# A change to a kernel

A Trainium2 kernel in raw Bass. Each change is traced through the code before it is run; then its result is given, and at the end why.

## The inputs

From the reference program:

~~~python
D_MODEL = 1024
BATCH = 1
SEQ = 256
DEPTH = 2
D_MIX = D_MODEL
HG_HEADS = 4
HG_DK = 64
HG_DV = 64
HG_QK = HG_HEADS * HG_DK
HG_W = HG_HEADS * HG_DV
GD_HEADS = 4
GD_DK = 128
GD_DV = 128
GD_QK = GD_HEADS * GD_DK
GD_W = GD_HEADS * GD_DV
RG_W = D_MIX - HG_W - GD_W
RG_BLOCKS = 4
RG_BD = RG_W // RG_BLOCKS
RG_C = 8.0
CONV_W = 4
D_FF = 2816
CHUNK = 64
EPS = 1e-6
SPLIT_SIZES = (HG_QK, HG_QK, HG_W, HG_W, GD_QK, GD_QK, GD_W, GD_W, GD_HEADS, GD_HEADS, RG_W, RG_W)
SPLIT_POINTS = tuple(int(p) for p in np.cumsum(SPLIT_SIZES)[:-1])
N_IN = int(sum(SPLIT_SIZES))
DEPTH_2 = 1
PLE_DIM = 256
RET_HEADS = 4
RET_QK_DIM = 256
RET_V_DIM = 512
RET_CHUNK = 128
RET_ROPE_BASE = 10000.0
DIL_GROUPS = ((128, 1), (512, 4), (2048, 16))
DIL_SLOTS = 8
DIL_HEAD_DIM = 64
DIL_BLOCK = 128
ROPE_THETA = 500000.0
ROPE_DIM = DIL_HEAD_DIM // 4
D_FF_2 = 4 * D_MODEL
RET_QK_W = RET_HEADS * RET_QK_DIM
RET_V_W = RET_HEADS * RET_V_DIM
DIL_HEADS = len(DIL_GROUPS) * DIL_SLOTS
def setup_inputs(seed=0):
    out = dict(first_inputs(seed))
    for name, value in second_inputs(seed + 1).items():
        if name != "x":
            out[name + "_2"] = value
    return out
def setup_inputs(seed=0):
    import zlib
    import numpy as np
    out = dict(_drawn_inputs(seed))
    spreads = {}
    factors = {'hg_norm_w': 4.696,
     'gd_norm_w': 3.373,
     'rg_br': 6.645,
     'rg_bi': 4.56,
     'norm_ffn2': 3.65,
     'b_gate_2': 8.0,
     'g_post_mix_2': 4.082,
     'g_pre_mlp_2': 12.963,
     'g_post_mlp_2': 19.656,
     'g_pre_ple_2': 33.549,
     'b_ple_gate_2': 64.0,
     'g_post_ple_2': 25.806}
    for name, (base, spread) in spreads.items():
        noise = np.random.default_rng([zlib.crc32(name.encode()), seed]).standard_normal(out[name].shape)
        drawn = base * np.exp(spread * noise) if base else spread * noise
        out[name] = jnp.asarray(drawn.astype(out[name].dtype))
    for name, factor in factors.items():
        out[name] = (out[name] * factor).astype(out[name].dtype)
    return out
~~~

## The kernel

This version passes the check below. Parts that the changes do not touch are left out, as marked.

~~~python
from contextlib import ExitStack
import numpy as np
import concourse.bass as bass
from concourse import mybir
ALU = mybir.AluOpType
ACT = mybir.ActivationFunctionType
AX = mybir.AxisListType
F32 = mybir.dt.float32
F32R = mybir.dt.float32r
I32 = mybir.dt.int32
P = 128
T = 256
NT = T // P
D = 1024
KD = D // P
# ... lines 16 to 18 left out
PANEL = KD * PC
# ... lines 20 to 23 left out
HP = P // 2
# ... lines 25 to 27 left out
DIL_G, DIL_S, DIL_D = 3, 8, 64
DIL_HALF = DIL_D // 4 // 2
RAW_SLOTS, SPLIT_SLOTS, OP_SLOTS = 3, 2, 4
AHEAD = ("gd_ss", "spread", "rg_scan", "hg_prep")
EARLY = 2
# ... lines 33 to 89 left out
def build(nc, ap, out, stop_at=None):
    ctx = ExitStack()
    with ctx:
# ... lines 93 to 95 left out
        def sem(name):
            if name not in sems:
                sems[name] = ctx.enter_context(nc.semaphore(name))
            return sems[name]
        raw = sb("raw", [P, RAW_SLOTS, PANEL])
        w_hi = sb("w_hi", [P, SPLIT_SLOTS, PANEL], F32R)
        w_lo = sb("w_lo", [P, SPLIT_SLOTS, PANEL], F32R)
        u_hi = sb("u_hi", [P, KD, T], F32R)
        u_lo = sb("u_lo", [P, KD, T], F32R)
        op_hi = sb("op_hi", [P, OP_SLOTS, 2 * T], F32R)
        op_lo = sb("op_lo", [P, OP_SLOTS, 2 * T], F32R)
        x = sb("x", [P, KD, T])
        u32 = sb("u32", [P, KD, T])
        sq = sb("sq", [P, KD, T])
# ... lines 110 to 112 left out
        cols = sb("cols", [P, NCOL])
# ... lines 114 to 120 left out
        acc = ctx.enter_context(nc.psum_tensor("acc", [P, KD * T], F32))
# ... lines 122 to 127 left out
        def c(name, i=0, n=1, rows=P):
            o = COL_AT[name] + i
            return cols[0:rows, o:o + n]
# ... lines 131 to 135 left out
        def view(at, *shape):
            n = int(np.prod(shape))
            v = arena[:, at:at + n]
# ... lines 139 to 182 left out
        halves = [slice(0, HP), slice(HP, P)]
        def gained_chunk(t, n_ops, b):
            return t[:, (n_ops + b) % OP_SLOTS, :].rearrange("p (a t) -> p a t", t=T)
# ... lines 186 to 204 left out
        ya = view(13568, KD, T)
# ... lines 206 to 209 left out
        sga = view(0, KD, T)
        yb = view(2048, KD, T)
        gate_t = view(2048, KD, T)
# ... lines 213 to 218 left out
        schedule, panels, ops = [], [], []
        bank_users = []
        n_col = n_act = n_dve = n_row = 0
        count = {"norm": 0, "fill": 0, "x": 0, "normed": 0, "group": 0}
# ... lines 223 to 225 left out
        def panel(src, kt, ncols, kind, xop, ready, **more):
            nonlocal n_col, n_act, n_dve, n_row
            r = dict(p=len(panels), src=src, kt=kt, nc=ncols, kind=kind, xop=xop, ready=ready, **more)
            if kind != "row" and early[0]:
                n_scaled[0] += 1
                r.update(xop=g_op(early[1]["ops"]), ready=[], gained=count["fill"] if early[0] == EARLY else None, scaled=n_scaled[0],
                         norm=count["norm"], fill=early[1], half=EARLY - early[0])
# ... lines 233 to 245 left out
            panels.append(r)
            schedule.append(("panel", r))
            return r
        def wide(w, c0, ready, dst):
            nonlocal n_col, n_act
            for half in range(2):
                get = (lambda kk, half=half: u_op(4 * half + kk))
                r = dict(p=len(panels), src=w[:, 4 * half:4 * half + 4, c0:c0 + 2 * PC], kt=KD // 2, nc=2 * PC, kind="W",
                         xop=get, ready=ready, half=half, c=n_col, by="act", dst=dst)
                panels.append(r)
                schedule.append(("panel", r))
            for m in range(NT):
                n_act += 1
                bank_users.append(("act", n_act))
                n_col += 1
            r["n"] = n_act
            return r
        def step(name, **more):
            schedule.append((name, dict(panel=len(panels), nx=count["x"], op=len(ops), **more)))
        def g_op(n_ops):
            def get(kk):
                return tuple(gained_chunk(t, n_ops, kk // 2)[:, kk % 2, :] for t in (op_hi, op_lo))
            return get
        def u_op(kk):
            return u_hi[:, kk, :], u_lo[:, kk, :]
        def fill(**more):
            count["fill"] += 1
# ... lines 273 to 285 stand in the diff
            count["x"] += 1
            step("x_update", kind=kind, group=count["group"], **more)
            if kind in ("half", "whole"):
                acc_reader[0] = ("x_updated", 4 * count["x"])
            if kind == "post":
                count["normed"] += 1
                acc_reader[0] = ("acc_normed", count["normed"])
        def operand(src, ready):
            r = dict(r=len(ops), src=src, ready=ready)
            ops.append(r)
            return r
        def op_tiles(r):
            def get(kk):
                s = r["r"] % OP_SLOTS
                return op_hi[:, s, T * kk:T * kk + T], op_lo[:, s, T * kk:T * kk + T]
            return get
        def kpn(w):
            return w.rearrange("(k p) n -> p k n", p=P)
        def row_gemm_panel(w, i, r, first, last, base=None):
            if r is not None:
                ready = [("op_ready", r["r"] + 1)]
                r["panel"] = len(panels)
                get = op_tiles(r)
            else:
                ready = base[0]
                get = (lambda kk, i=i: base[1](2 * i + kk))
            if first and acc_reader[0]:
                ready = ready + [acc_reader[0]]
            panel(kpn(w)[:, 2 * i:2 * i + 2, :], 2, D, "row", get, ready, first=first, last=last)
            if last:
                count["group"] += 1
        def ffn(layer, gain, gate, up, down):
            f = pre_norm(gain, KD * layer)
            n = D_FF // PC
            todo = None
            for i in range(n):
                g = panel(kpn(gate)[:, :, i * PC:(i + 1) * PC], KD, PC, "A", u_op, [("u_ready", 4 * f)],
                          by="act", evac=("silu_h", len(ops)))
                if (layer, i, gain) == (0, 1, "norm_ffn1"):
                    step("setup")
                if (layer, i, gain) == (0, 2, "norm_ffn1"):
                    step("setup_rest")
                if i:
                    step("op_lo", r=todo)
                u = panel(kpn(up)[:, :, i * PC:(i + 1) * PC], KD, PC, "A", u_op, [], by="dve",
# ... lines 331 to 334 left out
                step("op_hi", r=r)
                todo = r
            step("op_lo", r=todo)
            row_gemm_panel(down, n - 1, todo, n == 1, True)
            x_update("half")
        def mixer(l):
            f = pre_norm("norm_mix", KD * l)
            w = kpn(ap["w_in"][l])
            ready = [("u_ready", 4 * f)]
            def cp(c0, n, kind, evac, by="act"):
                return panel(w[:, :, c0:c0 + n], KD, n, kind, u_op, ready, by=by, evac=evac)["n"]
            def y_operand(i, ready):
                r = operand(u32[:, 2 * i:2 * i + 2, :].rearrange("p a b -> p (a b)"), [ready])
                step("op_hi", r=r)
                step("op_lo", r=r)
# ... lines 350 to 409 left out
            x_update("whole")
# ... lines 411 to 420 left out
        def second_block():
            n = norm_sum("x")
            x_update("final", norm=n)
# ... lines 424 to 428 left out
            def cp(c0, kind, evac):
                return panel(w[:, :, c0:c0 + PC], KD, PC, kind, u_op, ready, by="act", evac=evac)["n"]
# ... lines 431 to 447 left out
            for h in range(RET_H):
# ... lines 449 to 456 left out
                for i in range(2):
                    r = operand(ry[h % 2][:, 2 * i:2 * i + 2, :].rearrange("p a b -> p (a b)"), [("ret_y_ready", h + 1)])
                    step("op_hi", r=r)
                    step("op_lo", r=r)
# ... lines 461 to 481 left out
            for i in range(4):
                r = panel(w[:, :, 10752 + i * PC:10752 + (i + 1) * PC], KD, PC, "A", u_op, [], by="act",
# ... lines 484 to 488 left out
            for i in range(2):
                r = operand(u32[:, 2 * i:2 * i + 2, :].rearrange("p a b -> p (a b)"), [("dil_ot", i + 1)])
                step("op_hi", r=r)
                step("op_lo", r=r)
# ... lines 493 to 499 left out
            for i in range(4):
                e = cp(11776 + i * PC, "A", ("gate_bias", sga[:, 2 * i:2 * i + 2, :], "b_gate_2", KD + 2 * i, None))
                step("mixed", i=i, evac=e, dil_op=rs_dil)
                r = operand(u32[:, 2 * i:2 * i + 2, :].rearrange("p a b -> p (a b)"), [("mixed_ready", i + 1)])
                step("op_hi", r=r)
                step("op_lo", r=r)
# ... lines 506 to 508 left out
            n = norm_sum("acc")
            x_update("post", norm=n, gain="g_post_mix_2")
# ... lines 511 to 515 left out
            for i in range(16):
                panel(kpn(ap["w_up_2"][0])[:, :, i * PC:(i + 1) * PC], KD, PC, "A", u_op,
                      [("u_ready", 4 * f)], by="act", evac=("relu", len(ops)))
                step("relu2", r=len(ops), evac=n_act)
                if i == 1:
                    step("op_hi", r=todo)
                    step("op_lo", r=todo)
                if i:
                    row_gemm_panel(ap["w_down_2"][0], i - 1, todo, i == 1, False)
                r = operand(hid[:, len(ops) % 2, :], [("hid_ready", i + 1)] + [("panel_used", len(panels) + 1)] * (i == 0))
                todo = r
                if i:
                    step("op_hi", r=r)
                    step("op_lo", r=r)
            row_gemm_panel(ap["w_down_2"][0], 15, todo, False, True)
            p_op = operand(p32.rearrange("p a b -> p (a b)"), [("p_loaded", 16)])
            step("op_hi", r=p_op)
            step("op_lo", r=p_op)
            n = norm_sum("acc")
            x_update("post", norm=n, gain="g_post_mlp_2")
# ... lines 536 to 539 left out
            for i in range(4):
                e = panel(kpn(ap["w_ple_gate_2"][0])[:, :, i * PC:(i + 1) * PC], KD, PC, "A", u_op,
# ... lines 542 to 544 left out
            n = norm_sum("gated")
            x_update("post_gated", norm=n, gain="g_post_ple_2")
        if stop_at in (None, "first", "mix2", "mlp2"):
            second_block()
        for i, (what, r) in enumerate(schedule):
            if what == "x_update":
                r["gained"] = next((w for w, _ in schedule[i + 1:] if w in ("gained", "norm_sum")), None) == "gained"
        n_x, n_panels = count["x"], len(panels)
        def split_view(t, r):
            return t[:, r["p"] % SPLIT_SLOTS, 0:r["kt"] * r["nc"]]
# ... lines 555 to 557 left out
        def bank_done(eng, r, b):
            if b < 3:
                eng.wait_ge(sem("acc_bank"), 3 * (r["group"] - 1) + b + 1)
# ... lines 561 to 570 left out
        def angles(eng, link, ang, turns, o, part, shift_turns, shift):
# ... lines 572 to 575 left out
            link(ts(turns, turns, magic, None, ALU.subtract))
# ... lines 577 to 587 left out
        def _(sp):
            for b in range(4):
                sp.dma_start(x[:, 2 * b:2 * b + 2, :], ap["x_t"][:, 2 * b:2 * b + 2, :]).then_inc(sem(f"x_loaded{b}"), 16)
                if b == 0:
                    sp.dma_start(cols[:, :], ap["columns"]).then_inc(sem("cols_loaded"), 16)
            for what, r in schedule:
                if what == "panel":
                    p = r["p"]
                    if p == RAW_SLOTS:
                        sp.dma_start(cst[:, :], ap["constants"]).then_inc(sem("cst_loaded"), 16)
                        sp.dma_start(rg_w[:, :], ap["rg_w"]).then_inc(sem("rg_w_loaded"), 16)
                    if p >= RAW_SLOTS:
                        sp.wait_ge(sem("w_hi_ready"), p - RAW_SLOTS + 1)
                        sp.wait_ge(sem("w_lo_ready"), p - RAW_SLOTS + 1)
                    dst = raw[:, p % RAW_SLOTS, 0:r["kt"] * r["nc"]].rearrange("p (k n) -> p k n", k=r["kt"])
                    sp.dma_start(dst, r["src"]).then_inc(sem(f"raw_loaded{p % RAW_SLOTS}"), 16)
# ... lines 604 to 607 left out
        def _(pool):
# ... lines 609 to 641 left out
            def rope(r):
# ... lines 643 to 646 left out
                for i in range(2):
# ... lines 648 to 653 left out
                    tt(x1, x1, b, ALU.subtract)
# ... lines 655 to 675 left out
        def _(pe):
            def mm(o, a, b, start=True, stop=True):
                return pe.matmul(o, a, b, start=start, stop=stop, skip_group_check=True)
            def gemm(r):
# ... lines 680 to 683 left out
                u_ready = dict(r["ready"]).get("u_ready")
                if r["kind"] not in ("row", "W") and r["c"] >= 3:
                    col_bank_free(pe, r["c"] - 3)
                pe.wait_ge(sem("w_hi_ready"), p + 1)
                pe.wait_ge(sem("w_lo_ready"), p + 1)
                wh = split_view(w_hi, r).rearrange("p (k n) -> p k n", k=r["kt"])
                wl = split_view(w_lo, r).rearrange("p (k n) -> p k n", k=r["kt"])
                if r["kind"] == "row":
                    order = [(kk, m) for kk in range(r["kt"]) for m in range(KD)]
                    if r["last"]:
                        order = [(kk, m) for b in range(4) for kk in range(r["kt"]) for m in (2 * b, 2 * b + 1)]
                    for kk, m in order:
                        xh, xl = r["xop"](kk)
                        o = acc[:, T * m:T * m + T]
                        m_ = slice(P * m, P * m + P)
# ... lines 699 to 701 left out
                        if r["last"] and kk == r["kt"] - 1 and m % 2 and m < KD - 1:
                            last.then_inc(sem("acc_bank"), 1)
                elif r["kind"] == "W":
                    for m in range(NT):
# ... lines 706 to 708 left out
                        m_ = slice(P * m, P * m + P)
# ... lines 710 to 716 left out
                else:
                    for m in range(max(r["nc"] // P, 1)):
                        o = colb[:, r["c"] % 3, T * m:T * m + T]
                        for kk in range(r["kt"]):
                            xh, xl = r["xop"](kk)
                            if m == 0 and kk % 2 == 0 and r.get("gained"):
                                pe.wait_ge(sem("gained"), 4 * (r["gained"] - 1) + kk // 2 + 1)
                            if m == 0 and kk % 2 == 0 and u_ready:
                                pe.wait_ge(sem("u_ready"), u_ready - 3 + kk // 2)
                            m_ = slice(P * m, P * m + P)
# ... lines 727 to 732 left out
                            if m == 0 and kk % 2 and r.get("gained"):
                                sums(r["norm"], kk // 2)
                last.then_inc(sem("panel_used"), 1)
            def sums(n, b):
# ... lines 737 to 739 left out
                for kk in (2 * b, 2 * b + 1):
                    last = mm(aux[:, 0:T], ones, sq[:, kk, :], kk == 0, kk == KD - 1)
                if b == 3:
                    last.then_inc(sem("norm_summed"), 1)
            def norm_sum(r):
                if r["next"] != "fill":
                    for b in range(4):
                        sums(r["n"], b)
# ... lines 748 to 783 left out
            def gd_x0(r):
                l = r["l"]
                for j in range(NT):
                    pe.wait_ge(sem("gd_x"), 2 * l + j + 1)
                    for h in range(GD_H):
                        for b in halves:
                            at = slice(HP * h, HP * h + HP)
                            last = mm(bank[j][b, at], xx[b, j, 1, at], ident[b, b])
                    last.then_inc(sem("gd_x0"), 1)
            def gd_y(r):
                l, i = r["l"], r["i"]
                for j in range(NT):
                    pe.wait_ge(sem("gd_xx"), 12 * l + 2 * (i - 1) + j + 1)
                    for h in range(GD_H):
                        at = slice(HP * h, HP * h + HP)
                        if i < 6:
                            for b in halves:
                                last = mm(bank[2 + j][b, at], ltc[b, j, at], xx[b, j, 0, at])
                        else:
                            last = mm(bank[2 + j][halves[1], at], lto[halves[0], j, at], xx[halves[0], j, 0, at])
                    last.then_inc(sem("gd_y"), 1)
            def gd_z(r):
                l, i = r["l"], r["i"]
                for j in range(NT):
# ... lines 808 to 812 left out
                    for h in range(GD_H):
                        at, at2 = slice(HP * h, HP * h + HP), slice(HP * (4 + h), HP * (5 + h))
                        if i < 6:
                            for b in halves:
                                mm(bank[j][b, at], xx[b, j, 1, at], yl[b, j, at])
                            for b in halves:
                                last = mm(bank[j][b, at2], yl[b, j, at], xx[b, j, 1, at])
                        else:
                            last = mm(bank[2 + j][halves[0], at2], yl[halves[1], j, at],
                                      xt[halves[1], j, P * h + HP:P * h + P])
                    last.then_inc(sem("gd_z"), 1)
            def hg_level(r):
# ... lines 825 to 837 left out
                for i in range(4 if n else 0):
                    ch, at, o = i // 2, P * (i % 2), slice(HP * i, HP * i + HP)
                    for s in range(1 if n == 1 else 2):
                        for par in range(2):
                            if n < 8:
                                e = de[halves[par], n % 4, T * ch + at + HP * s:T * ch + at + HP * s + HP]
                                a = q = e
                                if n == 1:
                                    q = de[halves[par], n % 4, T * ch + at + HP:T * ch + at + P]
                            else:
                                a, q = (v[halves[par], ch, at + HP * s:at + HP * s + HP] for v in (hk, hq))
# ... lines 849 to 871 left out
            def gd_chunks(r):
                l = r["l"]
                hs = [slice(P * h, P * h + P) for h in range(GD_H)]
# ... lines 875 to 905 left out
            def ret_scores(r):
# ... lines 907 to 910 left out
                for s0, n, at in ((0, T, 0), (P, P, T)):
                    for i in range(2):
                        last = mm(aux[:, at:at + n], rqk[:, 8 + 2 * h + i, s0:s0 + P], rqk[:, 2 * h + i, s0:T], i == 0, i == 1)
                last.then_inc(sem("ret_scores"), 1)
            def ret_values(r):
# ... lines 916 to 920 left out
                for i in range(4):
                    o = colb[:, i // 2, T * (i % 2):T * (i % 2) + T]
                    e = slice(RET_V * h + P * i, RET_V * h + P * i + P)
# ... lines 924 to 944 left out
            def dil(r):
# ... lines 946 to 948 left out
                def scores(i):
# ... lines 950 to 952 left out
                    for j, g, at, n, _ in dil_units[u]:
                        t = 4 * g + pair
                        for par in range(2):
                            last = mm(dil_banks[i % 2][par][:, at:at + n], qt[halves[par], t, P * j:P * j + P],
                                      kt_[halves[par], t, 0:n])
                    last.then_inc(sem("dil_scores"), 1)
                def turn(a):
# ... lines 960 to 962 left out
                    for g in range(DIL_G):
                        for b, at in enumerate((P * g, 3 * P + T * g, 3 * P + T * g + P)):
                            i = 3 * g + b
                            last = pe.transpose(colb[:, i // 4, P * (i % 4):P * (i % 4) + P], ds_[a % 4][:, at:at + P], ident)
                    last.then_inc(sem("dil_p_turned"), 1)
                def values(a):
# ... lines 969 to 971 left out
                    for j in range(NT):
                        at = 2 * DIL_D * (a % 4) + DIL_D * j
                        for g in range(DIL_G):
                            v = slice(64 * (8 * g + a), 64 * (8 * g + a) + 64)
                            for s in range(j + 1):
                                pt = dp[:, P * (3 * g + j + s):P * (3 * g + j + s + 1)]
                                for b in halves:
                                    last = mm(bank[3][b, at:at + DIL_D], pt[:, b], av[:, s, v],
# ... lines 980 to 991 left out
                        if i < n_units:
                            scores(i)
                    values(2 * p + 1)
            def dil_end(r):
                pe.wait_ge(sem("dil_o"), 2)
                for t in range(4):
                    for j in range(NT):
                        last = pe.transpose(acc[:, T * t + P * j:T * t + P * j + P], do[:, j, P * t:P * t + P], ident)
                last.then_inc(sem("dil_o_turned"), 1)
            run = {"panel": gemm, "norm_sum": norm_sum, "gd_ss": gd_ss, "rg_gates": rg_gates,
                   "spread": spread, "gd_scores": gd_scores, "gd_x0": gd_x0, "gd_y": gd_y, "gd_z": gd_z,
                   "hg_level": hg_level, "hg_out": hg_out, "gd_chunks": gd_chunks, "gd_norm": gd_norm, "ret_scores": ret_scores,
                   "ret_values": ret_values, "ret_norm": ret_norm, "dil_turn": dil_turn, "dil": dil,
                   "dil_end": dil_end}
            for what, r in schedule:
                if what in run:
                    run[what](r)
        @block.scalar
        def _(act):
            chain = [0]
            def link(ins):
                chain[0] += 1
                ins.then_inc(sem("act_chain"), 1)
                act.wait_ge(sem("act_chain"), chain[0])
            def split_hi(r):
                p = r["p"]
# ... lines 1018 to 1030 stand in the diff
            def split_hi_to(p):
                while n_hi[0] <= min(p, n_panels - 1):
                    split_hi(panels[n_hi[0]])
                    n_hi[0] += 1
            def act_t_free(n):
                if n >= 2:
                    name, v = ops[n - 2]["ready"][0]
                    act.wait_ge(sem(name), v)
            n_wide = [0]
            def wide_out(r):
                if r["half"] == 0:
                    return
                n_wide[0] += 1
                if r.get("tok", 0) >= 2:
                    act.wait_ge(sem("dil_turned"), 2 * r["tok"] - 2)
                for m in range(NT):
                    if m == 0:
                        act.wait_ge(sem("wide_first"), n_wide[0])
                    else:
                        act.wait_ge(sem("panel_used"), r["p"] + 1)
                    act.activation(r["dst"][:, m, :], colb[:, (r["c"] + m) % 3, :], ACT.Copy).then_inc(sem("act_evac"), 1)
            def panel(r):
                split_hi_to(r["p"] + 1)
                if r.get("scaled"):
                    fill(r["fill"], r["half"])
                    split_hi_to(r["p"] + 2)
                if r["kind"] == "W":
# ... lines 1058 to 1061 left out
                if r.get("scaled"):
                    act.wait_ge(sem("scaled"), r["scaled"])
# ... lines 1064 to 1070 left out
                    ins = act.activation(act_t[:, what[1] % 2, :], src, ACT.Silu)
                elif what[0] == "relu":
                    act_t_free(what[1])
                    ins = act.activation(act_t[:, what[1] % 2, :], src, ACT.Relu)
                elif what[0] == "tap":
                    act.activation(what[1], src2, ACT.Copy)
                    for t in range(2):
                        ins = act.activation(what[2][:, t, :], src2[:, t, :], ACT.Copy, scale=c("gd_conv_w", what[3] + t))
                elif what[0] == "gate_bias":
                    if what[4] is not None and what[4] >= 2:
                        act.wait_ge(sem("ya_gated"), what[4] - 1)
                    for m in range(2):
                        dst = what[1] if len(what[1].shape) == 3 else what[1].rearrange("p (a b) -> p a b", b=T)
                        ins = act.activation(dst[:, m, :], src2[:, m, :], ACT.Sigmoid, bias=c(what[2], what[3] + m))
                else:
                    fn = {"copy": ACT.Copy, "gelu": ACT.Gelu_apprx_tanh, "sigmoid": ACT.Sigmoid, "silu": ACT.Silu}[what[0]]
                    ins = act.activation(what[1], src2, fn)
                ins.then_inc(sem("act_evac"), 1)
            def ln_exp_tables():
                act.preload_act_table_set("natural_log_exp_and_others")
            def rstd_from(o, s, scale, b2=0.0):
                link(act.activation(o, s, ACT.Ln, bias=bias_eps, scale=scale))
                return act.activation(o, o, ACT.Exp, scale=-0.5, bias=b2)
            def norm_sum(r):
                for b in range(4):
                    s = slice(2 * b, 2 * b + 2)
                    if r["src"] == "x":
                        if r["x"] == 0:
                            act.wait_ge(sem(f"x_loaded{b}"), 16)
                        if r["x"]:
                            act.wait_ge(sem("x_updated"), 4 * (r["x"] - 1) + b + 1)
                        src = x[:, s, :]
                    elif r["src"] == "acc":
                        bank_done(act, r, b)
                        src = bank[b].rearrange("p (a t) -> p a t", t=T)
                    else:
                        act.wait_ge(sem("gated_ready"), b + 1)
                        src = gate_t[:, s, :]
# ... lines 1109 to 1115 stand in the diff
                ln_exp_tables()
                act.wait_ge(sem("norm_summed"), r["n"])
                rstd_from(rstd[:, :], aux[:, 0:T], 1.0 / D).then_inc(sem("rstd_ready"), 1)
            def fill(r, half):
                for i in (2 * half, 2 * half + 1):
                    act.wait_ge(sem("u32_ready"), 4 * (r["n"] - 1) + i + 1)
                    act.activation(u_hi[:, 2 * i:2 * i + 2, :], u32[:, 2 * i:2 * i + 2, :], ACT.Copy)\
                        .then_inc(sem("u_hi_ready"), 1)
            def op_hi_(r):
                r = r["r"]
                for name, v in r["ready"]:
                    act.wait_ge(sem(name), v)
                if r["r"] >= OP_SLOTS:
                    act.wait_ge(sem("panel_used"), ops[r["r"] - OP_SLOTS]["panel"] + 1)
                src = r["src"]
                if isinstance(src, tuple):
                    src = u32[:, 2 * src[1]:2 * src[1] + 2, :].rearrange("p a b -> p (a b)")
                act.activation(op_hi[:, r["r"] % OP_SLOTS, :], src, ACT.Copy).then_inc(sem("op_hi_ready"), 1)
            def setup(r):
                act.wait_ge(sem("setup_a"), 1)
                act.activation(small[0:8, 34:36], c("a_log_rows", 0, 2, 8), ACT.Exp)
                act.activation(small[:, 36:40], small[:, 36:40], ACT.Exp, scale=-1.0)
                act.activation(small[:, 112:116], small[:, 112:116], ACT.Exp).then_inc(sem("setup_e"), 1)
            def gate_rows(r):
                l = r["l"]
                act.wait_ge(sem("gates_z"), l + 1)
                act.activation(gt[1], gt[0], ACT.Sigmoid).then_inc(sem("gates_sig"), 1)
                link(act.activation(gt[3], gt[2], ACT.Abs))
                act.activation(gt[4], gt[3], ACT.Exp, scale=-1.0).then_inc(sem("gates_e"), 1)
            def gd_conv(r):
                l, i = r["l"], r["i"]
                act.wait_ge(sem("gd_conv"), 2 * (6 * l + i + 1))
                s = slice(2 * i, 2 * i + 2)
# ... lines 1149 to 1152 left out
            def gd_ss(r):
# ... lines 1154 to 1159 left out
                act.activation(flat[:, 0:1024], flat[:, 0:1024], ACT.Exp, scale=-0.5, bias=bias_lndk)
                act.activation(flat[:, 1024:2048], flat[:, 1024:2048], ACT.Exp, scale=-0.5).then_inc(sem("gd_rn"), 1)
            def rg_gates(r):
# ... lines 1163 to 1170 left out
                for t in range(2):
                    ins = act.activation(rt[:, t, :], r_ig[:, t, :], ACT.Tanh, scale=sp4[:, 2 * l + t:2 * l + t + 1])
                ins.then_inc(sem("rg_tanh"), 1)
            def rg_scan(r):
# ... lines 1175 to 1177 left out
                act.activation(rsq, rsq, ACT.Exp, scale=0.5).then_inc(sem("rg_root"), 1)
# ... lines 1179 to 1195 left out
            def gd_reset(l, j):
                yl4 = yl[:, j, :].rearrange("p (h t) -> p h t", t=HP)
                act.activation(yl4, bc(k("half_ident", 0, HP), 1, 4), ACT.Copy).then_inc(sem("gd_reset"), 1)
            def gd_x0(r):
                l = r["l"]
                for j in range(NT):
                    act.wait_ge(sem("gd_x0"), 2 * l + j + 1)
                    act.activation(xx[:, j, 0, :], bank[j][:, 0:4 * HP], ACT.Copy).then_inc(sem("gd_xx"), 1)
                for j in range(NT):
                    gd_reset(l, j)
            def gd_y(r):
                l, i = r["l"], r["i"]
                if i == 6:
                    b = halves[1]
                    for j in range(NT):
                        act.wait_ge(sem("gd_y"), 12 * l + 10 + j + 1)
                        act.activation(yl[b, j, :], bank[2 + j][b, 0:4 * HP], ACT.Copy).then_inc(sem("gd_y64"), 1)
            def gd_z(r):
                l, i = r["l"], r["i"]
                for j in range(NT):
# ... lines 1216 to 1218 left out
                    lo, hi = halves
                    if i < 5:
                        act.activation(xx[:, j, :, :].rearrange("p a b -> p (a b)"), bank[j], ACT.Copy).then_inc(sem("gd_xx"), 1)
                        gd_reset(l, j)
                    elif i == 5:
                        act.activation(xx[lo, j, 0, :], bank[j][lo, 0:4 * HP], ACT.Copy).then_inc(sem("gd_xx"), 1)
                        act.activation(x4[hi, :, HP:P], z4[hi], ACT.Copy).then_inc(sem("gd_xt_diag"), 1)
                        act.activation(x4[lo, :, 0:HP], z4[lo], ACT.Copy)
                    else:
                        act.activation(x4[lo, :, HP:P], z4[lo], ACT.Copy).then_inc(sem("gd_solved"), 1)
            def hg_out(r):
                l = r["l"]
                act.wait_ge(sem("hg_copied"), 9 * l + 9)
                lo = halves[0]
                act.activation(hat[lo].rearrange("p a b t -> p (a b) t")[:, :, 0:HP], hatc[lo].rearrange("p a b t -> p (a b) t"),
                               ACT.Copy).then_inc(sem("hg_turned"), 1)
                act.wait_ge(sem("hg_o"), l + 1)
                link(act.activation(ho, tail(l)[0].rearrange("p (a b) -> p a b", b=T), ACT.Copy))
                act.activation(sq[:, 0:2, :], ho, ACT.Square).then_inc(sem("hg_sq"), 1)
                for n in range(3):
                    act.wait_ge(sem("gd_turned"), 3 * l + n + 1)
                    dst = vtok[:, n, :] if n < 2 else ktok.rearrange("p a b -> p (a b)")
                    act.activation(dst, aux[:, :], ACT.Copy).then_inc(sem("gd_tok"), 1)
            def gd_chunks(r):
# ... lines 1243 to 1246 left out
                act.activation(st.rearrange("p a b -> p (a b)"), tail(l)[0], ACT.Copy).then_inc(sem("gd_state_copied"), 1)
            def gd_norm(r):
                l = r["l"]
                for i in range(2):
                    s = slice(2 * i, 2 * i + 2)
# ... lines 1252 to 1263 left out
            def ret_values(r):
# ... lines 1265 to 1270 left out
                link(act.activation(ry[h % 2].rearrange("p a b -> p (a b)"), colb[:, 0:2, :].rearrange("p a b -> p (a b)"), ACT.Copy))
# ... lines 1272 to 1281 left out
            def dil_turn(r):
# ... lines 1283 to 1285 left out
                act.activation(dst, aux[:, :].rearrange("p (a b) -> p a b", b=T), ACT.Copy).then_inc(sem("dil_turn_copied"), 1)
            def dil(r):
                def weights(a):
                    act.wait_ge(sem("dil_max"), a + 1)
                    d = ds_[a % 4]
                    for j in range(NT):
                        at, n = (0, 3 * P) if j == 0 else (3 * P, 6 * P)
                        ins = act.activation(d[:, at:at + n], d[:, at:at + n], ACT.Exp,
# ... lines 1294 to 1296 left out
                def turned(a):
# ... lines 1298 to 1300 left out
                    act.activation(dp, colb[:, :, :].rearrange("p a b -> p (a b)")[:, 0:9 * P], ACT.Copy)\
                        .then_inc(sem("dil_pt"), 1)
                for p in range(DIL_S // 2):
                    weights(2 * p)
                    weights(2 * p + 1)
                    turned(2 * p)
                    turned(2 * p + 1)
            run = {"panel": panel, "norm_sum": norm_sum, "op_hi": op_hi_, "setup": setup, "gate_rows": gate_rows,
                   "gd_conv": gd_conv, "gd_ss": gd_ss, "rg_gates": rg_gates, "rg_scan": rg_scan, "spread": spread,
                   "hg_prep": hg_prep, "hg_exponents": hg_exponents, "gd_x0": gd_x0, "gd_y": gd_y, "gd_z": gd_z, "hg_out": hg_out,
                   "gd_chunks": gd_chunks, "gd_norm": gd_norm, "ret_sines": ret_sines, "ret_values": ret_values,
                   "ret_norm": ret_norm, "dil_sines": dil_sines, "dil_turn": dil_turn, "dil": dil}
            for what, r in schedule:
                if what in AHEAD + ("gate_rows", "gd_conv", "rg_gates", "gd_chunks"):
                    split_hi_to(r["panel"] + 1)
                if what in run:
                    run[what](r)
        @block.vector
        def _(dve):
            chain = [0]
            def link(ins):
                chain[0] += 1
                ins.then_inc(sem("dve_chain"), 1)
                dve.wait_ge(sem("dve_chain"), chain[0])
            normed = [0]
            tt, ts, stt = dve.tensor_tensor, dve.tensor_scalar, dve.scalar_tensor_tensor
# ... lines 1327 to 1344 stand in the diff
                split_lo_to(r["p"] + 1)
                if r.get("scaled"):
                    fill(r["fill"], r["half"])
                if r["kind"] in ("row", "W"):
                    return
                src = colb[:, r["c"] % 3, :]
                if r.get("scaled"):
                    dve.wait_ge(sem("rstd_ready"), r["norm"])
                if r.get("scaled") or r["by"] == "dve":
                    dve.wait_ge(sem("panel_used"), r["p"] + 1)
                if r.get("scaled"):
                    s = src[:, 0:T * max(r["nc"] // P, 1)].rearrange("p (a t) -> p a t", t=T)
                    tt(s, s, bc(rstd[:, :], 1, r["nc"] // P), ALU.mult).then_inc(sem("scaled"), 1)
                    split_lo_to(r["p"] + 2)
                if r["by"] != "dve":
                    return
                if r.get("scaled"):
                    dve.wait_ge(sem("scaled"), r["scaled"])
                what = r["evac"]
                if what[0] == "h":
                    n = what[1]
                    dve.wait_ge(sem("act_evac"), what[2])
                    if n >= 2:
                        dve.wait_ge(sem("op_hi_ready"), n - 1)
                        dve.wait_ge(sem("op_ready"), n - 1)
                    tt(hid[:, n % 2, :], act_t[:, n % 2, :], src, ALU.mult).then_inc(sem("dve_evac"), 1)
                else:
                    dve.tensor_copy(what[1], src[0:what[3], 0:T]).then_inc(sem("dve_evac"), 1)
                    dve.wait_ge(sem("dve_evac"), r["n"])
            def relu2(r):
                dve.wait_ge(sem("act_evac"), r["evac"])
                n = r["r"]
                dve.wait_ge(sem("op_hi_ready"), n - 1)
                dve.wait_ge(sem("op_ready"), n - 1)
                tt(hid[:, n % 2, :], act_t[:, n % 2, :], act_t[:, n % 2, :], ALU.mult).then_inc(sem("hid_ready"), 1)
            def op_lo_(r):
                r = r["r"]
                dve.wait_ge(sem("op_hi_ready"), r["r"] + 1)
                src = r["src"]
                if isinstance(src, tuple):
                    src = u32[:, 2 * src[1]:2 * src[1] + 2, :].rearrange("p a b -> p (a b)")
                s = r["r"] % OP_SLOTS
# ... lines 1387 to 1405 stand in the diff
                for i in range(2 * half, 2 * half + 3):
                    if i < 2 * half + 2:
                        s = slice(2 * i, 2 * i + 2)
                        for kk in (2 * i, 2 * i + 1):
                            ins = stt(u32[:, kk, :], x[:, kk, :], c(r["gain"], r["at"] + kk), rstd[:, :], ALU.mult, ALU.mult)
                        ins.then_inc(sem("u32_ready"), 1)
                    if i > 2 * half:
                        dve.wait_ge(sem("u_hi_ready"), 4 * (r["n"] - 1) + i)
                        s = slice(2 * i - 2, 2 * i)
                        tt(u_lo[:, s, :], u32[:, s, :], u_hi[:, s, :].bitcast(F32), ALU.subtract).then_inc(sem("u_ready"), 1)
            update = [None]
            def x_update(r):
                def chunk(b):
                    s = slice(2 * b, 2 * b + 2)
                    if r["kind"] in ("half", "whole"):
                        bank_done(dve, r, b)
                        ins = stt(x[:, s, :], bank[b].rearrange("p (a t) -> p a t", t=T),
                                  0.5 if r["kind"] == "half" else 1.0, x[:, s, :], ALU.mult, ALU.add)
                    elif r["kind"] == "final":
                        for i in (2 * b, 2 * b + 1):
                            ins = stt(x[:, i, :], x[:, i, :], c("norm_final", i), rstd[:, :], ALU.mult, ALU.mult)
                    else:
                        ins = tt(x[:, s, :], x[:, s, :], u32[:, s, :], ALU.add)
                    ins.then_inc(sem("x_updated"), 1)
                    dve.wait_ge(sem("x_updated"), 4 * (r["nx"] - 1) + b + 1)
                if r["kind"] not in ("half", "whole"):
                    dve.wait_ge(sem("rstd_ready"), r["norm"])
                if r["kind"] in ("post", "post_gated"):
                    for i in range(KD):
                        src = acc[:, T * i:T * i + T] if r["kind"] == "post" else gate_t[:, i, :]
                        ins = stt(u32[:, i, :], src, c(r["gain"], i), rstd[:, :], ALU.mult, ALU.mult)
# ... lines 1437 to 1443 left out
                if not r["gained"]:
                    for b in range(4):
                        chunk(b)
            def setup(r):
# ... lines 1448 to 1452 left out
                tt(small[:, 112:114], lb[:, 0:2], small[:, 116:118], ALU.subtract)
                tt(small[:, 114:116], lb[:, 2:4], small[:, 116:118], ALU.subtract).then_inc(sem("setup_a"), 1)
            def setup_rest(r):
# ... lines 1456 to 1470 left out
                link(tt(lbv[:, 2:4], e1, e0, ALU.subtract))
# ... lines 1472 to 1482 left out
            def gate_cum(r):
# ... lines 1484 to 1487 left out
                link(stt(g[5], g[2], 0.0, g[5], ALU.max, ALU.add))
                link(ts(g[5], g[5], neg_a[:, l:l + 1], None, ALU.mult))
                for j in range(NT):
                    s = slice(P * j, P * j + P)
# ... lines 1492 to 1494 left out
                stt(gates_c[:, :], g[1], k("sel_beta", 0, 1, 8), g[7], ALU.mult, ALU.add).then_inc(sem("gates_ready"), 1)
            def spread(r):
# ... lines 1497 to 1500 left out
                for j in range(NT):
                    for h in range(GD_H):
                        ins = stt(dt_[:, j, P * h:P * h + P], acc[:, 1024 + T * h + P * j:1024 + T * h + P * j + P],
                                  gcol[:, 8 * j + 4 + h:8 * j + 5 + h], k("neg", 0, P), ALU.subtract, ALU.add)
                ins.then_inc(sem("gates_diff"), 1)
            def conv(done, dst, src, w, taps, b=None):
                for n, tap in enumerate(taps):
                    for t in range(2):
                        if n or b is None:
                            if n:
                                dve.wait_ge(sem("dve_chain"), chain[0] - (n < len(taps) - 1 or t == 0))
                            ins = stt(dst[:, t, :], src[:, t, tap:tap + T], w(tap, t), dst[:, t, :], ALU.mult, ALU.add)
# ... lines 1513 to 1546 left out
            def gd_scores(r):
# ... lines 1548 to 1553 left out
                for j in range(NT):
# ... lines 1555 to 1560 left out
                    lo, hi = halves
                    for dst, src in ((c4[lo], (lo, slice(0, 4), lo)), (c4[hi], (hi, slice(0, 4), hi)), (o4[lo], (lo, slice(0, 4), hi))):
                        ins = stt(dst, l4[src], -1.0, rb[src], ALU.mult, ALU.mult)
# ... lines 1564 to 1566 left out
                    dve.memset(xt[hi, j, :].rearrange("p (h t) -> p h t", t=P)[:, :, 0:HP], 0.0)
# ... lines 1568 to 1593 left out
            def hg_exponents(r):
# ... lines 1595 to 1601 left out
                tt(dv[:, :, 1, :], cv[:, :, 1, :], mid, ALU.subtract)
                tt(dv[:, :, 0, :], mid, cv[:, :, 0, :], ALU.subtract).then_inc(sem("hg_de"), 1)
# ... lines 1604 to 1640 left out
            def gd_chunks(r):
# ... lines 1642 to 1653 left out
                for t in range(2):
                    ins = stt(u32[:, t, :], ho[:, t, :], c("hg_norm_w", l), hrs[:, T * t:T * t + T], ALU.mult, ALU.mult)
# ... lines 1656 to 1659 left out
                link(tt(tmp, v4[1], tmp, ALU.subtract))
# ... lines 1661 to 1663 left out
            def gd_out(r):
                l = r["l"]
                for i in range(2):
                    s = slice(2 * i, 2 * i + 2)
# ... lines 1668 to 1671 left out
                    link(stt(y, tail(l)[(2, 0)[i]].rearrange("p (a t) -> p a t", t=T), c("gd_norm_w", l), grs[:, s, :],
# ... lines 1673 to 1691 left out
            def dil_rope(r):
# ... lines 1693 to 1695 left out
                for j in range(NT):
# ... lines 1697 to 1706 left out
                    tt(x1, x1, b, ALU.subtract)
                    ins = tt(x2, x2, a, ALU.add)
                ins.then_inc(sem("dil_roped"), 1)
            def dil(r):
                dve.wait_ge(sem("dmask_loaded"), 16)
                def outputs(q):
                    s = slice(8 * q, 8 * q + 8)
# ... lines 1714 to 1721 left out
                for p in range(DIL_S // 2):
                    for u in range(3):
                        i = 3 * p + u
                        dve.wait_ge(sem("dil_scores"), i + 1)
                        for par in range(2):
                            if p >= 2 and u == 0:
                                dve.wait_ge(sem("dil_p_turned"), 2 * (p - 2) + par + 1)
                            n, at = sum(v[3] for v in dil_units[u]), dil_units[u][0][4]
                            ins = stt(ds_[2 * (p % 2) + par][:, at:at + n], dil_banks[i % 2][par][:, 0:n], DIL_D ** -0.5,
                                      dmask[:, at:at + n], ALU.mult, ALU.add)
# ... lines 1732 to 1756 left out
            def mixed(r):
                i = r["i"]
                s = slice(2 * i, 2 * i + 2)
# ... lines 1760 to 1773 left out
            run = {"panel": panel, "op_lo": op_lo_, "gained": gained, "x_update": x_update, "gate_rows": gate_rows,
# ... lines 1775 to 1784 left out
            dve.wait_ge(sem("cols_loaded"), 16)
            for what, r in schedule:
                if what in AHEAD:
                    split_lo_to(r["panel"] + 1)
                if what in run:
                    run[what](r)
def kernel(**inputs):
# ... lines 1792 to 1805 left out
    for g, name in enumerate(("rg_wr", "rg_wi")):
        for n in range(4):
            s = slice(64 * (n % 2), 64 * (n % 2) + 64)
# ... lines 1809 to 1811 left out
    data = {
        "x_t": i["x"][0].T.reshape(KD, P, T).transpose(1, 0, 2),
# ... lines 1814 to 1824 left out
    out = nc.dram_tensor("out", (P, KD, T), F32, kind="ExternalOutput").ap()
# ... lines 1826 to 1829 left out
~~~

## The check

Each version is built for the chip and then run in the instruction-level simulator with its race detector on. The run must end, and the outputs must be finite and agree with the reference within bounds. A version can fail by a data race, a semaphore race, a deadlock, NaN or inf, wrong values, a read of memory that it has not written, or a refusal by the build. The simulator fills memory that was never written with NaN and refuses most reads of bytes that still belong to an earlier tile. The race detector takes semaphore waits and drains, with what follows from them, as order. Queue order serves between TensorE's matmuls and transposes, except in the row-tile case below; on another engine it does not order a compute instruction's write after an earlier compute instruction's read, whatever the distance. It also counts as data races, when nothing orders them, two engines on one PSUM bank and 32-partition quadrant, reads included; two matmuls from different row tiles of one tiling mode into one bank and quadrant; and two Pool instructions in which different Q7 cores both read or both write the same 16 partitions, the cores being counted from each operand's start partition. A wait on an engine's compute instruction covers its earlier compute instructions. Most reads of SBUF or PSUM bytes last written under another tensor's name are refused, padding included.

## Change 1, to the kernel above

~~~diff
--- before.py
+++ after.py
@@ -273,13 +273,13 @@
             early[0] = EARLY
             early[1] = dict(n=count["fill"], panel=len(panels), ops=len(ops), **more)
             return count["fill"]
-        def norm_sum(src, next_="x_update"):
+        def norm_sum(src, next_="x_update", **more):
             count["norm"] += 1
-            step("norm_sum", n=count["norm"], src=src, x=count["x"], group=count["group"], next=next_, fill=count["fill"])
+            step("norm_sum", n=count["norm"], src=src, x=count["x"], group=count["group"], next=next_, fill=count["fill"], **more)
             return count["norm"]
         def pre_norm(gain, at):
             step("gained", gain=gain, at=at, n=count["fill"] + 1)
-            n = norm_sum("x", "fill")
+            n = norm_sum("x", "fill", gain=gain, at=at)
             f = fill(norm=n, gain=gain, at=at)
             return f
         def x_update(kind, **more):
@@ -1018,13 +1018,6 @@
                 act.wait_ge(sem(f"raw_loaded{p % RAW_SLOTS}"), 16 * (p // RAW_SLOTS + 1))
                 if p >= SPLIT_SLOTS:
                     act.wait_ge(sem("panel_used"), p - SPLIT_SLOTS + 1)
-                if r.get("scaled"):
-                    for kk in range(KD):
-                        s = slice(kk * r["nc"], (kk + 1) * r["nc"])
-                        ins = act.activation(split_view(w_hi, r)[:, s], raw[:, p % RAW_SLOTS, s], ACT.Copy,
-                                             scale=c(r["fill"]["gain"], r["fill"]["at"] + kk))
-                    ins.then_inc(sem("w_hi_ready"), 1)
-                    return
                 act.activation(split_view(w_hi, r), raw[:, p % RAW_SLOTS, 0:r["kt"] * r["nc"]], ACT.Copy)\
                     .then_inc(sem("w_hi_ready"), 1)
             n_hi = [0]
@@ -1109,7 +1102,10 @@
                     if r["src"] == "x" and r["next"] == "fill":
                         if b == 3:
                             act.wait_ge(sem("panel_used"), r["panel"])
-                        act.activation(gained_chunk(op_hi, r["op"], b), src, ACT.Copy).then_inc(sem("g_hi_ready"), 1)
+                        for t in range(2):
+                            ins = act.activation(gained_chunk(op_hi, r["op"], b)[:, t, :], x[:, 2 * b + t, :], ACT.Copy,
+                                                 scale=c(r["gain"], r["at"] + 2 * b + t))
+                        ins.then_inc(sem("g_hi_ready"), 1)
                     act.activation(sq[:, s, :], src, ACT.Square).then_inc(sem("sq_ready"), 1)
                 if r["next"] == "fill":
                     split_hi_to(r["panel"] + (r["n"] > 1))
@@ -1327,18 +1323,11 @@
             def split_lo(r):
                 p = r["p"]
                 dve.wait_ge(sem("w_hi_ready"), p + 1)
-                if r.get("scaled"):
-                    for kk in range(KD):
-                        s = slice(kk * r["nc"], (kk + 1) * r["nc"])
-                        ins = stt(split_view(w_lo, r)[:, s], raw[:, p % RAW_SLOTS, s], c(r["fill"]["gain"], r["fill"]["at"] + kk),
-                                  split_view(w_hi, r)[:, s].bitcast(F32), ALU.mult, ALU.subtract)
-                    ins.then_inc(sem("w_lo_ready"), 1)
-                    return
                 tt(split_view(w_lo, r), raw[:, p % RAW_SLOTS, 0:r["kt"] * r["nc"]],
                    split_view(w_hi, r).bitcast(F32), ALU.subtract).then_inc(sem("w_lo_ready"), 1)
             n_lo = [0]
             def split_lo_to(p):
-                while n_lo[0] <= min(p, n_panels - 1):
+                while n_lo[0] <= min(p, n_panels - 1) and not panels[n_lo[0]].get("gained"):
                     split_lo(panels[n_lo[0]])
                     n_lo[0] += 1
             def panel(r):
@@ -1387,19 +1376,23 @@
                 tt(op_lo[:, s, :], src, op_hi[:, s, :].bitcast(F32), ALU.subtract).then_inc(sem("op_ready"), 1)
             def g_lo_(r, b):
                 dve.wait_ge(sem("g_hi_ready"), 4 * (r["n"] - 1) + b + 1)
-                s = slice(2 * b, 2 * b + 2)
-                tt(gained_chunk(op_lo, r["op"], b), x[:, s, :], gained_chunk(op_hi, r["op"], b).bitcast(F32), ALU.subtract).then_inc(sem("gained"), 1)
+                hi, lo = gained_chunk(op_hi, r["op"], b), gained_chunk(op_lo, r["op"], b)
+                for t in range(2):
+                    ins = stt(lo[:, t, :], x[:, 2 * b + t, :], c(r["gain"], r["at"] + 2 * b + t), hi[:, t, :].bitcast(F32),
+                              ALU.mult, ALU.subtract)
+                ins.then_inc(sem("gained"), 1)
             def gained(r):
                 for b in range(4):
                     if r["nx"] == 0:
                         dve.wait_ge(sem(f"x_loaded{b}"), 16)
                     else:
                         update[0](b)
+                    if b == (0 if r["nx"] else 3):
+                        split_lo(panels[n_lo[0]])
+                        n_lo[0] += 1
                     if b:
                         g_lo_(r, b - 1)
                 g_lo_(r, 3)
-                if r["nx"] == 0:
-                    split_lo_to(0)
             def fill(r, half):
                 dve.wait_ge(sem("rstd_ready"), r["norm"])
                 dve.wait_ge(sem("panel_used"), r["panel"])
~~~

### Trace

1. The hunks in order.
 - `norm_sum`/`pre_norm`: the schedule record now carries `gain` and `at`. No memory is touched.
 - `split_hi`: the eight per-kk gain activations are removed. Every panel now uses the single plain Copy from `raw` to `w_hi`, with one `w_hi_ready`.
 - ACT `norm_sum`: the copy of x into `op_hi` becomes two Copies per chunk with `scale=c(...)`, so `cols` is read. One `g_hi_ready` per chunk.
 - `split_lo`: the gain form is removed, leaving the plain subtract into `w_lo`.
 - `split_lo_to`: it stops at a panel whose `gained` is set.
 - `g_lo_`: two `stt` per chunk, x times a `cols` scalar minus hi, into `op_lo`. One `gained`.
 - DVE `gained`: it now calls `split_lo(panels[n_lo[0]])` at b=0 (nx>0) or b=3 (nx=0). The tail `split_lo_to(0)` is gone.

2. Algebra. Formerly the weight rows carried the gain and x was the bare operand. Now the operand is gain·x and the weight is bare. For chunk b and t, column kk = 2b+t, so `r["at"] + 2 * b + t` runs at+0..at+7, the same set as `at + kk`. Shapes: `gained_chunk(...)[:, t, :]` is [128, 256] and `x[:, 2 * b + t, :]` is [128, 256]; the scalar is [128, 1]. Hi rounds gain·x and lo is gain·x − hi. The second scaled panel has `gained=None` but uses the same `g_op`, and its weights are bare too because both gain branches keyed on `scaled` were removed. The product is consistent, and `rstd` is still multiplied at evacuation.

3. Counts. Each `for t` loop increments once, after t=1, so `g_hi_ready` and `gained` still rise by 1 per chunk and by 4 per norm. PE waits `4 * (r["gained"] - 1) + kk // 2 + 1`: 1..4 for the first fill, 5..8 for the second. The increment is on the second instruction, and a wait on it covers the first. The counts agree.

4. Does the explicit `split_lo` take the right panel? The `gained` step is scheduled when len(panels)=p, and the next non-row panel is p, with `gained` set. While handling panel p−1, DVE calls `split_lo_to(p)`, which splits up to p−1 and stops at p, so n_lo=p. For the first norm n_lo=0 and panel 0 has `gained=1`. Afterwards n_lo=p+1, and panel p calls `split_lo_to(p+1)` with a `gained=None` panel. Index right where the printed lines show it.

5. Can that `split_lo` wait for ever? It waits `w_hi_ready` p+1.
 - nx>0: ACT ran `split_hi_to(r["p"] + 1)` in panel p−1, giving `split_hi(p)` ahead of `norm_sum`; it needs `panel_used` ≥ p−1 and the raw load, neither of which needs the later DVE work. Only then does ACT need `x_updated`, which chunk 0 has already raised and chunks 1..3 raise after the split.
 - nx=0: ACT performs `split_hi(0)` after its four chunks, which wait only x loads; DVE reaches the split at b=3 after g_lo 0 and 1, needing `g_hi_ready` 1 and 2. It then does g_lo 2 and 3. No cycle.
 - SP loads panel q only after `w_lo_ready` ≥ q−2. With w_lo of p delayed, panels p+1 and p+2 can still load, and ACT's `split_hi_to(p+1)` needs only p+1.

6. Slot ownership. `op_hi` chunk b uses slot (n_ops+b)%4, four different slots; the wait on `panel_used` at b=3 and the positions of the writes stay as they were. `w_lo` slot reuse follows `w_hi_ready` p+1, which ACT raised after `panel_used` p−1. Nothing new is overwritten.

7. The moved reads of `cols`: who orders them on each engine? DVE executes `dve.wait_ge(sem("cols_loaded"), 16)` before its loop, so `g_lo_` is covered. For ACT, the block from `def _(act)` through `split_hi`, and its dispatch loop, is printed with no wait on `cols_loaded`. Formerly ACT's first read of `cols` was in `split_hi` of panel 0, after `raw_loaded0` ≥ 16, a DMA that SP issues after the `cols` DMA, and after all four x loads.

8. Now ACT's first norm, n=1, x=0, b=0. The lines are `act.wait_ge(sem(f"x_loaded{b}"), 16)`, i.e. `x_loaded0`, then the Copy with `scale=c(r["gain"], r["at"] + 2 * b + t)`. SP's order is x chunk 0 (`x_loaded0`), then `sp.dma_start(cols[:, :], ap["columns"])` (`cols_loaded`), then x chunks 1..3. Thus `x_loaded0` belongs to a transfer issued before `cols` and says nothing of it, even on the generous reading that a wait covers earlier DMAs of its queue.

9. Could another wait reach ACT first? At b=0 the `panel_used` wait is skipped, and at b=3 it would be for 0. `gained` on DVE does wait for `cols_loaded`, but ACT at x=0 takes no semaphore from DVE before this Copy: `g_hi_ready` and `sq_ready` flow outward, and `setup_a` belongs to a step after panel 0 and its neighbours. The printed first ffn starts with `pre_norm`; the driver lines that call it are left out, but no printed ACT step goes ahead of this norm. The write of `cols` by DMA and the read by ACT are therefore unordered. The Trainium skill's DMA page adds that DMA completion is not FIFO per issuing engine and that only the full semaphore count means the data landed, so b=1..3 have no better proof from hardware either.

10. Later norms, n>1: ACT waits `x_updated`, raised by DVE after its `cols_loaded` wait. Those reads are ordered. Operand legality: a [128, 1] fp32 scale on ACTIVATE and a pointer scalar in `stt` are both accepted forms.

11. Weighing: arithmetic, counts, slots and progress close. The first scaled Copy on ACT reads `cols` while its load may still be in flight, at the very start of the run and on every schedule. The missing order is what the race detector should report first. Forecast: a data race on `cols` between the SP load and ACT's first gained Copy.

Verdict before the run: it fails with a data race (chance of passing: 9 in 100).

### Result

The version failed with a data race.

~~~text
RaceCondition: Single-core race (core 0)
READ(cols) without proper synchronization with prior op WRITE(cols) that updates cols_loaded to 16, but this READ only waited on cols_loaded >= 0. The prior op is SDMA packets on HWDGE queue of SP (qSPDynamicHW) engines 0,1,2,3,4,5,6,7,8,9,10,11,12,13,14,15 (#1 on engine 0).
Prior Instruction I-53 :  SP DMACopy out=[dt.float32@cols_set:[[268, 128], [1, 268]]] in=[dt.float32@columns_set:[[268, 128], [1, 268]]] queue=qSPDynamicHW mode=Copy oob_is_err=True cce_op=AluOpType.bypass single_packet=False ant_dge_precooked=True  update:S[cols_loaded]+=16
Current Instruction I-16425 : ACT Activation wait:S[x_loaded0]>=16 out=[dt.float32r@op_hi_set:[[2048, 128], [1, 256]]] in=[dt.float32@x_set:[[2048, 128], [1, 256]], 0, dt.float32@cols_set:[[268, 128], [1, 1]], 0] func=ActivationFunctionType.Copy 
~~~

## Trying a fix

Step 8 found this fault: I-16425 is ACT's first gained Copy, holding only x_loaded0 >= 16, against I-53, the SP load of cols. ACT needs its own wait for cols_loaded at 16 before that read; beside the x_loaded wait, every first-norm Copy is covered.

~~~diff
--- before.py
+++ after.py
@@ -1091,4 +1091,5 @@
                         if r["x"] == 0:
                             act.wait_ge(sem(f"x_loaded{b}"), 16)
+                            act.wait_ge(sem("cols_loaded"), 16)
                         if r["x"]:
                             act.wait_ge(sem("x_updated"), 4 * (r["x"] - 1) + b + 1)
~~~

The full count of cols_loaded now precedes every scaled Copy of the first norm, and later ACT reads of cols follow on the same engine. SP issues that load before any wait, so no cycle arises, and its one increment makes 16 exact. The remaining risk is a second fault behind this early stop, chiefly in the moved split_lo, whose index rests partly on left-out lines. Counts and slots close where printed, so a pass is likely. Chance of passing: 88 in 100.

The patched version passed the check.

The run confirms that the wait cures the race on `cols`, with no second fault shown behind it; the patched version was not run on a chip. The change is kept whole. ACT gives up starting its first gained Copy before `cols` has landed, which that read needs anyway. The wait is repeated for all four chunks of the first norm, and only the first pass needs it.

## Why change 1 failed

A read must be ordered after the load it uses, here by a wait on a count that covers the load. By the Trainium skill's DMA page, an engine's increment lands only after its earlier writes. So `raw_loaded0` protected ACT's first read of the gain in `split_hi` before the change: SP issued that 128-partition load after `cols`, over the same engines. `x_loaded0` belongs to an earlier load. On a chip too, ACT could scale by stale bytes.

The trace in hindsight. The forecast was right, and steps 7 and 8 decided it.

Step 9 is wrong that "b=1..3 have no better proof from hardware either". SP issues those x loads after `cols`, on the same queue and, with 128 partitions outermost, over the same 16 engines. Each engine's increment lands after its earlier writes, so the full count of `x_loaded1` covers `cols`. Completion out of issue order bites where a later DMA uses fewer engines. Only chunk 0 was exposed.

Step 9 could speak only of printed ACT steps, since the driver lines are left out; the message settles what matters, that no earlier wait on ACT covered the load. The index in step 4 was likewise traced only where lines are printed; for it the text has the simulator's pass of the patched version.

To carry over. When a change moves the use of a loaded constant to an earlier instruction or another engine, find what orders that engine's first read after the load, such as a wait on the load's own semaphore, a wait for the full count of a later DMA of the same queue that runs on all the DMA engines of the load, or a wait on another engine's instruction that follows such a wait. A wait on a DMA issued earlier does not cover it.
